# A change to a kernel

A Trainium2 kernel in raw Bass. Each change is traced through the code before it is run; then its result is given, and at the end why.

## The inputs

From the reference program:

~~~python
D_MODEL = 1024
BATCH = 1
SEQ = 2048
DEPTH = 1
N_META = 16
D_SSM = D_MODEL // 2
D_POOL = D_MODEL - D_SSM
SSM_GROUP = 16
SSM_GROUPS = D_SSM // SSM_GROUP
SSM_STATE = 64
POOL_WINDOWS = (2, 4, 8, 16)
POOL_GROUPS = len(POOL_WINDOWS)
POOL_GROUP_DIM = D_POOL // POOL_GROUPS
D_FF = ((8 * D_MODEL // 3 + 255) // 256) * 256
STEP_MIN = 1e-3
STEP_MAX = 1e-1
EPS = 1e-6
_first_inputs = first_inputs
_narrow_inputs = first_inputs
CHUNK = 64
D_MIX = D_MODEL
D_ATT = D_MIX // 2
N_ATT_HEADS = 8
ATT_HEAD_DIM = D_ATT // N_ATT_HEADS
LEFT_CHUNKS = 8
BAND = (LEFT_CHUNKS + 1) * CHUNK
REL_CLIP = 128
D_GLA_V = D_MIX - D_ATT
N_GLA_HEADS = 4
D_GLA_K = D_GLA_V // 2
GLA_HEAD_K = D_GLA_K // N_GLA_HEADS
GLA_HEAD_V = D_GLA_V // N_GLA_HEADS
GLA_LOW_RANK = 16
GLA_TAU = 16.0
D_PLE = 256
LN_EPS = 1e-5
RMS_EPS = 1e-6
DEEPNORM_ALPHA = (2.0 * DEPTH) ** 0.25
DEEPNORM_BETA = (8.0 * DEPTH) ** -0.25
D_IN_PROJ = 4 * D_ATT + 2 * D_GLA_K + 2 * D_GLA_V + GLA_LOW_RANK
def setup_inputs(seed=0):
    out = dict(first_inputs(seed))
    for name, value in second_inputs(seed + 1).items():
        if name != "x":
            out[name + "_2"] = value
    return out
def setup_inputs(seed=0):
    import zlib
    import numpy as np
    out = dict(_drawn_inputs(seed))
    spreads = {}
    factors = {}
    for name, (base, spread) in spreads.items():
        noise = np.random.default_rng([zlib.crc32(name.encode()), seed]).standard_normal(out[name].shape)
        drawn = base * np.exp(spread * noise) if base else spread * noise
        out[name] = __import__('jax').numpy.asarray(drawn.astype(out[name].dtype))
    for name, factor in factors.items():
        out[name] = (out[name] * factor).astype(out[name].dtype)
    return out
~~~

## The kernel

This version passes the check below. Parts that the changes do not touch are left out, as marked.

~~~python
import math
from contextlib import ExitStack
import numpy as np
import concourse.bass as bass
from concourse import mybir
F32 = mybir.dt.float32
F32R = mybir.dt.float32r
U32 = mybir.dt.uint32
ALU = mybir.AluOpType
ACT = mybir.ActivationFunctionType
P = 128
D = 1024
KT = D // P
TOK = 2048
META = 16
NT = TOK // P
CH = 8
NCH = (TOK + META) // CH
MCH = META // CH
G, H, PS = 32, 16, 64
NQ = G // 2
W5 = 512
DFF = 2816
NJ = DFF // P
HALF = TOK // 2
HT = HALF // P
NWIN = 4
EPS = 1e-6
LN_EPS = 1e-5
BAND_T = 5
BAND_W = BAND_T * P
NHEAD = 8
AD = 64
# ... lines 34 to 46 left out
    def up(self):
        self.n += 1
        return self.sem, self.by
class Core:
    def __init__(self, nc, ctx, t):
# ... lines 52 to 54 left out
        self.banks = [ctx.enter_context(nc.psum_tensor(f"bank{i}", [P, 2, W5], F32))
# ... lines 56 to 67 left out
    def events(self, engine, n):
        return [self.event(engine) for _ in range(n)]
    def loads(self, n, queue="sp"):
        return [self.event(queue, 16) for _ in range(n)]
    def stage(self, **programs):
        with self.nc.Block() as block:
            for engine in ("sync", "gpsimd", "scalar", "vector", "tensor"):
                if engine in programs:
                    {"sync": block.sync, "gpsimd": block.gpsimd, "scalar": block.scalar,
                     "vector": block.vector, "tensor": block.tensor}[engine](programs[engine])
        for kind, s in self.held:
            self.idle.setdefault(kind, []).append((s.sem, s.base + s.n * s.by))
        self.held = []
    def sb(self, stack, name, shape, dt=F32, side=None):
        n = self.names[name] = self.names.get(name, 0) + 1
        return stack.enter_context(self.nc.sbuf_tensor(
            name if n == 1 else f"{name}_{n}", shape, dt, side=side))
# ... lines 85 to 87 left out
    def bank(self, i):
        return self.banks[i // 2][:, i % 2, :]
# ... lines 90 to 105 left out
def spread(ap, n):
    return bass.AP(tensor=ap.tensor, offset=ap.offset, ap=[list(x) for x in ap.ap] + [[0, n]])
def low_part(e, lo, src, hi):
    return e.tensor_tensor(lo, src, hi.bitcast(F32), ALU.subtract)
def row_source(c, name, n=D):
    rows = c.t["rows"]
# ... lines 112 to 144 left out
def input_projection(c, u_grp, vT):
    t, bank, ident = c.t, c.bank, c.ident
# ... lines 147 to 149 left out
    with ExitStack() as st:
# ... lines 151 to 203 left out
        def gpsimd(e):
            e.memset(ident[:, :], 0.0).then_inc(*ident_made.up())
            e.wait_ge(*ident_made(1))
            e.affine_select(out=ident[:, :], in_=ident[:, :], compare_op=ALU.not_equal, fill=1.0,
                            base=0, pattern=[[-1, P]], channel_multiplier=1).then_inc(
                *ident_made.up())
            e.wait_ge(*ext_made(2))
            e.dma_start(ext_d[:, :], ext[:, :]).then_inc(*ext_st.up())
            e.wait_ge(*ext_st(1))
            e.dma_start(c.skew[:, :, :], bass.AP(
                tensor=ext_d[:, :].tensor, offset=0,
                ap=[[EXT, NHEAD], [0, P], [1, EXT]])).then_inc(*skew_st.up())
            e.wait_ge(*u_out(1))
            e.dma_start(c.u_meta[:, :], um[0:META, :]).then_inc(*um_st.up())
        def scalar(e):
# ... lines 219 to 240 left out
            for n in range(1, n_all + 1):
# ... lines 242 to 248 left out
                dst, src = um[:, :], bank(2 + 2 * (m % 2))
                if r >= 0:
                    dst = u_grp[:, r // CH, :, r % CH, :]
                    src = src.rearrange("p (g h) -> p g h", h=H)
# ... lines 253 to 255 left out
        def vector(e):
# ... lines 257 to 279 left out
            for n in range(1, n_all + 2):
# ... lines 281 to 296 left out
                if n >= 2:
                    m, r = n - 2, tiles[n - 2]
                    src = bank(6 + m % 2).rearrange("p (j c) -> p j c", j=NWIN)
                    if r < 0:
                        dst, src = vT[:, :, 0:META], src[:, :, 0:META]
                    else:
                        lo = META + (r // CH) * HALF + r % CH
                        dst = vT[:, :, lo:lo + CH * (P - 1) + 1:CH]
# ... lines 305 to 345 left out
        c.stage(sync=sync, gpsimd=gpsimd, scalar=scalar, vector=vector, tensor=tensor)
# ... lines 347 to 359 left out
def ssm_tables(c, tab):
    t, bank, ident = c.t, c.bank, c.ident
    TW = 64
    with ExitStack() as st:
        W = [c.sb(st, f"W{x}", [P, NQ, CH, H]) for x in "ri"]
# ... lines 365 to 386 left out
        def complex_product(tt, outr, outi, xr, xi, yr, yi, tmps_, done=None):
# ... lines 388 to 468 left out
        def vector(e):
# ... lines 470 to 474 left out
            def ready():
# ... lines 476 to 547 left out
        def tensor(e):
            e.wait_ge(*v_made(1))
            for g0 in range(0, G, 8):
# ... lines 551 to 553 left out
                for side in range(2):
                    rows = slice(PS * side, PS * (side + 1))
# ... lines 556 to 571 left out
def ssm_run(c, tab, u_grp, g_tok):
    bank, ident = c.bank, c.ident
    NX1, NS = NCH - 1, NCH - MCH
    with ExitStack() as st:
# ... lines 576 to 579 left out
        S = c.sb(st, "S_ring", [P, 3, 2, NS])
# ... lines 581 to 586 left out
        def gpsimd(e):
            for q in range(NQ):
                i, j = q % 2, q % 3
                c2, s2 = tab["Tc"][:, q, MCH:NCH], tab["Ts"][:, q, MCH:NCH]
                Rr, Ri = R[:, i, 0, 1:NX1], R[:, i, 1, 1:NX1]
                e.wait_ge(*scanned(2 * q + 2))
                if q:
                    e.wait_ge(*s_sum(2 * q))
                for k, (a, b) in enumerate(((Rr, c2), (Ri, s2), (Rr, s2), (Ri, c2))):
                    if k:
                        e.wait_ge(*s_mult(4 * q + k))
                    e.tensor_tensor(zz[:, k, 0:NS], a, b, ALU.mult).then_inc(*s_mult.up())
                e.wait_ge(*s_mult(4 * q + 4))
                if q >= 3:
                    e.wait_ge(*y_mm(q - 2))
                e.tensor_tensor(S[:, j, 0, :], zz[:, 0, :], zz[:, 1, :], ALU.subtract).then_inc(
                    *s_sum.up())
                e.wait_ge(*s_sum(2 * q + 1))
                e.tensor_tensor(S[:, j, 1, :], zz[:, 2, :], zz[:, 3, :], ALU.add).then_inc(
                    *s_sum.up())
        def scalar(e):
            for q in range(NQ + 3):
# ... lines 609 to 621 left out
                if q >= 3:
                    m = q - 3
                    src = bank(1).rearrange("p (g b s h) -> p g b s h", g=2, b=2, s=CH)
# ... lines 625 to 629 left out
        def vector(e):
            for q in range(NQ):
                i, j = q % 2, q % 3
                if q >= 3:
                    e.wait_ge(*y_mm(q - 2))
                e.tensor_copy(U[:, j, :, 0:MCH], um8[:, :, 2 * q:2 * q + 2].rearrange(
                    "p c g -> p g c")).then_inc(*u_meta.up())
                xr, xi = bank(2 + 2 * i)[:, 0:NX1], bank(3 + 2 * i)[:, 0:NX1]
                tc, ts = tab["Tc"][:, q, 1:NCH], tab["Ts"][:, q, 1:NCH]
                z_ = [z[:, k, 0:NX1] for k in range(4)]
                e.wait_ge(*x_mm(q + 1))
                for k, (a, b) in enumerate(((xr, tc), (xi, ts), (xi, tc), (xr, ts))):
                    e.tensor_tensor(z_[k], a, b, ALU.mult).then_inc(*z_mult.up())
                e.wait_ge(*z_mult(4 * q + 2))
                e.tensor_tensor(z_[0], z_[0], z_[1], ALU.add).then_inc(*z_sum.up())
                e.wait_ge(*z_mult(4 * q + 4))
                e.tensor_tensor(z_[2], z_[2], z_[3], ALU.subtract).then_inc(*z_sum.up())
                rho = bass.AP(tensor=tab["rho"][:, :].tensor, offset=tab["rho"][:, q:q + 1].offset,
                              ap=[list(tab["rho"][:, q:q + 1].ap[0]), [0, NX1]])
                e.wait_ge(*z_sum(2 * q + 2))
                if q >= 2:
                    e.wait_ge(*s_mult(4 * (q - 2) + 4))
                for k in range(2):
                    e.tensor_tensor_scan(R[:, i, k, 0:NX1], rho, z_[2 * k], 0.0, ALU.mult,
                                         ALU.add).then_inc(*scanned.up())
        def tensor(e):
            for q in range(NQ + 3):
# ... lines 657 to 672 left out
                if 2 <= q < NQ + 2:
# ... lines 674 to 678 left out
                    for g in range(2):
                        o, rows = bank(6 + g)[:, 0:NS], slice(PS * g, PS * (g + 1))
# ... lines 681 to 694 left out
        c.stage(gpsimd=gpsimd, scalar=scalar, vector=vector, tensor=tensor)
def gate_and_pool(c, g_tok, vT, yT):
    t, bank, ident = c.t, c.bank, c.ident
    L = META + TOK
    with ExitStack() as st:
# ... lines 700 to 713 left out
        def scalar(e):
            for n in range(17):
                k, m = divmod(n, 4)
                if n < 16:
# ... lines 718 to 721 left out
                    dst = yT[:, 4 + k, :].rearrange("d (b s p) -> d b p s", b=2, s=CH)[
# ... lines 723 to 795 left out
        c.stage(sync=sync, scalar=scalar, vector=vector, tensor=tensor)
def w_out_stage(c, yT):
    t, bank = c.t, c.bank
    NX, NB = 3, 7
    with ExitStack() as st:
# ... lines 801 to 835 left out
        def gpsimd(e):
            e.memset(ones[:, :], 1.0).then_inc(*ones_made.up())
        def scalar(e):
            def split_y(n):
                i, src = n % 2, yT[:, :, n * P:(n + 1) * P]
# ... lines 841 to 869 left out
        def vector(e):
            def split_y(n):
                i, src = n % 2, yT[:, :, n * P:(n + 1) * P]
# ... lines 873 to 953 left out
        c.stage(sync=sync, gpsimd=gpsimd, scalar=scalar, vector=vector, tensor=tensor)
class Leaving:
# ... lines 956 to 966 left out
    def events(self):
        c = self.c
        self.h_sq, self.h_root, self.h_n = c.events("act", 3)
        (self.h_gf, self.h_st, self.h_mv, self.h_eps, self.h_var, self.h_rl, self.h_shift,
         self.h_b) = c.events("dve", 8)
        self.h_g, = c.events("pool", 1)
        self.h2_st = c.loads(HT)
    def scalar(self, e, group, ready=None):
# ... lines 975 to 989 left out
    def vector(self, e, group, rows_in):
# ... lines 991 to 1011 left out
        e.reciprocal(self.rl[:, ts_], ss).then_inc(*self.h_rl.up())
# ... lines 1013 to 1015 left out
    def gpsimd(self, e, group):
        acc = self.acc
        for i in range(4 * group, 4 * group + 4):
            e.wait_ge(*self.h_n(i + 1))
            e.tensor_tensor(acc[:, i, :], acc[:, i, :], self.lg[:, :], ALU.mult).then_inc(
                *self.h_g.up())
# ... lines 1022 to 1031 left out
def feed_forward(c, leave, acc):
    t, bank, banks, ident = c.t, c.bank, c.banks, c.ident
    LAST = 2 * NJ - 1
    with ExitStack() as st:
# ... lines 1036 to 1049 left out
        up = t["w_up"][0].rearrange("(k p) f -> p k f", p=P)
# ... lines 1051 to 1054 left out
        scaled, n_low, gu_low, d_low, mult, f_low, added = c.events("dve", 7)
# ... lines 1056 to 1111 left out
        def gpsimd(e):
            leave.gpsimd(e, 0)
            leave.gpsimd(e, 1)
        def scalar(e):
            def turn(half, i):
                for g in range(2):
                    e.wait_ge(*z_turned(16 * half + 2 * i + g + 1))
                    e.activation(n_hi[:, 4 * g:4 * g + 4, i * P:(i + 1) * P],
                                 bank(2 * (i % 2) + g).rearrange("p (j c) -> p j c", j=4),
                                 ACT.Copy).then_inc(*n_high.up())
            def split_gate_up(J):
# ... lines 1123 to 1125 left out
                e.activation(wg_hi[:, J % 2], wst[:, 0:2], ACT.Copy).then_inc(*gu_high.up())
            def split_down(J):
# ... lines 1128 to 1130 left out
                e.activation(wd_hi[:, :], wst[:, 2, :], ACT.Copy).then_inc(*d_high.up())
            def gate_up(J, nh):
# ... lines 1133 to 1139 left out
                e.activation(f_hi[:, J % 2, nh * W5:(nh + 1) * W5], ff[:, nh, :],
                             ACT.Copy).then_inc(*f_high.up())
# ... lines 1142 to 1158 left out
        def vector(e):
            def scale(half, i):
# ... lines 1161 to 1164 left out
                e.scalar_tensor_tensor(z[:, x, :], z[:, x, :], c.rs2[:, r:r + 1], g2[:, :],
                                       ALU.mult, ALU.mult).then_inc(*scaled.up())
# ... lines 1167 to 1173 left out
            def split_gate_up(J):
                e.wait_ge(*gu_high(J + 1))
                low_part(e, wg_lo[:, J % 2], wst[:, 0:2], wg_hi[:, J % 2]).then_inc(*gu_low.up())
            def split_down(J):
                e.wait_ge(*d_high(J + 1))
                low_part(e, wd_lo[:, :], wst[:, 2, :], wd_hi[:, :]).then_inc(*d_low.up())
            def gate_up(J, nh):
# ... lines 1181 to 1186 left out
                low_part(e, f_lo[:, J % 2, cs], ff[:, nh, :], f_hi[:, J % 2, cs]).then_inc(
# ... lines 1188 to 1228 left out
        def tensor(e):
            def turn(half, i):
                e.wait_ge(*scaled(8 * half + i + 1))
# ... lines 1232 to 1255 left out
            def down(J, m):
                i, d, rows = J % 2, pair_of(J, m), slice(m * P, (m + 1) * P)
# ... lines 1258 to 1286 left out
        c.stage(sync=sync, gpsimd=gpsimd, scalar=scalar, vector=vector, tensor=tensor)
BLOCKS = (("v", 1024, W5, "tok"), ("k", 512, W5, "T"), ("q", 0, W5, "T"), ("ag", 1536, W5, "tok"),
          ("gqk", 2048, W5, "T"), ("gv", 2560, W5, "tok"), ("glr", 3584, 16, "T"),
          ("gg", 3072, W5, "tok"))
def project(c, leave):
    t, bank, ident = c.t, c.bank, c.ident
    p = {name: c.scratch("p_" + name, [w, TOK] if kind == "T" else [TOK, w])
         for name, _, w, kind in BLOCKS}
    nb = len(BLOCKS)
    runs = [(half, b) for half in range(2) for b in range(nb)]
    with ExitStack() as st:
# ... lines 1298 to 1334 left out
        def sync(e):
            for what, *at in order():
                if what == "weights":
                    n, = at
                    _, c0, w, _ = BLOCKS[runs[n][1]]
                    for piece in range(4):
                        x, k = piece % 2, 4 * n + piece
                        if k >= 2:
                            e.wait_ge(*w_low(k - 1))
                        e.dma_start(wst[:, x, :, 0:w], wv[:, 2 * piece:2 * piece + 2, c0:c0 + w]
                                    ).then_inc(*w_in[x].up())
                elif what == "leave":
                    leave.store(e, 1, at[0])
                elif what == "tile":
# ... lines 1349 to 1358 left out
        def gpsimd(e):
            for what, *at in order():
                if what == "normalise":
                    leave.gpsimd(e, at[0])
                elif what == "product":
                    n, m = at
                    cnt = behind[n] + m
                    half, b = runs[n]
                    name, _, w, kind = BLOCKS[b]
                    rows = min(w, P) if kind == "T" else P
                    if kind == "tok":
                        dst = p[name][half * HALF + m * P:half * HALF + (m + 1) * P, :]
                    else:
                        cc, t0 = m // 2, half * HALF + m % 2 * W5
                        dst = p[name][cc * P:cc * P + rows, t0:t0 + W5]
                    e.wait_ge(*out(cnt + 1))
                    e.dma_start(dst, o_sb[0:rows, cnt % 4, :]).then_inc(*out_st[cnt % 4].up())
        def scalar(e):
            for what, *at in order():
                if what == "weights":
                    n, = at
                    w = BLOCKS[runs[n][1]][2]
                    for piece in range(4):
                        x, ks = piece % 2, slice(2 * piece, 2 * piece + 2)
                        e.wait_ge(*w_in[x](2 * n + piece // 2 + 1))
                        if n >= 2 and piece == 0:
                            e.wait_ge(*product(behind[n - 1]))
                        e.activation(w_hi[:, n % 2, ks, 0:w], wst[:, x, :, 0:w],
                                     ACT.Copy).then_inc(*w_high.up())
                elif what == "normalise":
                    leave.scalar(e, at[0])
                elif what == "tile":
                    half, i = at
                    for g in range(2):
                        e.wait_ge(*h_turned(16 * half + 2 * i + g + 1))
                        e.activation(hT_hi[:, 4 * g:4 * g + 4, i * P:(i + 1) * P],
                                     bank(6 + g).rearrange("p (j c) -> p j c", j=4),
                                     ACT.Copy).then_inc(*h_high.up())
                elif what == "product":
                    n, m = at
                    cnt = behind[n] + m
                    name, _, w, kind = BLOCKS[runs[n][1]]
                    rows = min(w, P) if kind == "T" else P
# ... lines 1402 to 1405 left out
                    e.activation(o_sb[0:rows, cnt % 4, :], bank(cnt % 6)[0:rows, :],
                                 ACT.Silu if name in ("ag", "gg") else ACT.Copy,
                                 scale=scale).then_inc(*out.up())
        def vector(e):
            for what, *at in order():
                if what == "weights":
                    n, = at
                    w = BLOCKS[runs[n][1]][2]
                    for piece in range(4):
                        ks = slice(2 * piece, 2 * piece + 2)
                        e.wait_ge(*w_high(4 * n + piece + 1))
                        low_part(e, w_lo[:, n % 2, ks, 0:w], wst[:, piece % 2, :, 0:w],
                                 w_hi[:, n % 2, ks, 0:w]).then_inc(*w_low.up())
                elif what == "normalise":
                    leave.vector(e, at[0], None)
                elif what == "leave":
                    leave.shift_out(e, at[0])
                elif what == "tile":
                    half, i = at
                    for g in range(2):
                        ks, cs = slice(4 * g, 4 * g + 4), slice(i * P, (i + 1) * P)
                        e.wait_ge(*h_high(16 * half + 2 * i + g + 1))
                        low_part(e, hT_lo[:, ks, cs], bank(6 + g).rearrange("p (j c) -> p j c", j=4),
                                 hT_hi[:, ks, cs]).then_inc(*h_low.up())
        def tensor(e):
            for what, *at in order():
                if what == "tile":
# ... lines 1433 to 1441 left out
                elif what == "product":
# ... lines 1443 to 1445 left out
                    _, _, w, kind = BLOCKS[b]
# ... lines 1447 to 1452 left out
                    if kind == "tok":
                        ms = slice(m * P, (m + 1) * P)
                        done = contraction(
                            e, bank(cnt % 6), [(hT_hi[:, k, ms], hT_lo[:, k, ms]) for k in range(KT)],
                            [(w_hi[:, i, k, :], w_lo[:, i, k, :]) for k in range(KT)])
                    else:
                        cs, ts_ = (slice(x * y, (x + 1) * y) for x, y in ((m // 2, P), (m % 2, W5)))
                        done = contraction(
                            e, bank(cnt % 6), [(w_hi[:, i, k, cs], w_lo[:, i, k, cs])
                                               for k in range(KT)],
                            [(hT_hi[:, k, ts_], hT_lo[:, k, ts_]) for k in range(KT)])
                    done.then_inc(*product.up())
        c.stage(sync=sync, gpsimd=gpsimd, scalar=scalar, vector=vector, tensor=tensor)
    return p
def band_attention(c, p):
    bank, banks, ident = c.bank, c.banks, c.ident
    c.mix = mix = c.scratch("mix", [TOK, D])
    with ExitStack() as st:
        bias = c.sb(st, "bias", [P, NHEAD, BAND_W])
        q_src = c.sb(st, "q_src", [P, TOK])
        k_src = c.sb(st, "k_src", [P, TOK])
        q_st = c.sb(st, "q_stack", [P, 2, TOK], F32R)
        k_hi = c.sb(st, "k_hi", [P, 2, TOK], F32R)
        k_lo = c.sb(st, "k_lo", [P, 2, TOK], F32R)
        v_src = c.sb(st, "v_src", [P, NT, 2, AD])
        v_hl = c.sb(st, "v_hl", [P, 2, NT, 2, 2, AD], F32R)
        ag = c.sb(st, "ag_sb", [P, 2, NT, P])
        S = c.sb(st, "S_sb", [P, 3, BAND_W])
        E = c.sb(st, "E_sb", [P, 3, BAND_W])
# ... lines 1482 to 1494 stand in the diff
        def geometry(u):
            h, qt = units[u]
            nk = min(qt + 1, BAND_T)
# ... lines 1498 to 1513 stand in the diff
                            *src_in.up())
# ... lines 1515 to 1526 stand in the diff
                e.dma_start(bias[:, h:h + n, :], bass.AP(
                    tensor=c.skew[:, :, :].tensor, offset=P - 1 + h * P * EXT,
                    ap=[[EXT - 1, P], [P * EXT, n], [1, BAND_W]])).then_inc(*bias_in[h].up())
# ... lines 1530 to 1571 stand in the diff
                    e.wait_ge(*maxed(m + 1))
                    if m >= 3:
                        e.wait_ge(*E_turned(m - 2))
                    e.activation(E[:, m % 3, 0:W], S[:, m % 3, 0:W], ACT.Exp, scale=-1.0,
                                 bias=mx[:, m % 8, 0:1],
                                 accum_out=mx[:, m % 8, 1:2]).then_inc(*exped.up())
                if 2 <= u < n_units + 2:
                    m = u - 2
                    W = geometry(m)[4]
                    e.wait_ge(*E_turned(m + 1))
                    if m >= 3:
# ... lines 1583 to 1617 stand in the diff
                    e.wait_ge(*ET_high(m + 1))
                    low_part(e, ET_lo[:, m % 3, 0:W], joined(banks[1 + m % 2], W),
                             ET_hi[:, m % 3, 0:W]).then_inc(*ET_low.up())
                if u < n_units:
                    h, qt, nk, k0, W = geometry(u)
                    if qt == 0:
                        e.wait_ge(*ends(2 if h == 0 else 4))
                    e.wait_ge(*scored(u + 1))
                    if u >= 3:
                        e.wait_ge(*exped(u - 2))
# ... lines 1628 to 1663 stand in the diff
                        w = min(x + W5, W) - x
                        ks = slice(k0 * P + x, k0 * P + x + w)
                        for part, kk in enumerate((k_lo, k_hi)):
                            done = e.matmul(banks[0][:, x // W5, 0:w],
                                            q_st[:, i, qt * P:(qt + 1) * P], kk[:, i, ks],
                                            start=part == 0, stop=part == 1)
                    done.then_inc(*scored.up())
                if 2 <= u < n_units + 2:
                    m = u - 2
                    nk, pb = geometry(m)[2], banks[1 + m % 2]
                    e.wait_ge(*exped(m + 1))
                    if m >= 2:
                        e.wait_ge(*ET_low(m - 1))
                    for j in range(nk):
# ... lines 1678 to 1701 stand in the diff
    NC = TOK // C
    UT = 4
    UC = UT * P // C
    NU = NT // UT
    NA, NS = 3, 6
    mix = c.mix
    units = [(hp, n) for hp in range(2) for n in range(NU)]
    nu, nt = len(units), len(units) * UT
    sc = 1.0 / 16.0
    with ExitStack() as st:
        q, k, L, eL, eN, qf, tmp = (c.sb(st, n, [P, 2, W5]) for n in (
            "gq", "gk", "gL", "eL", "eN", "q_fwd", "g_tmp"))
        reset = c.sb(st, "reset", [P, W5])
        lend = c.sb(st, "lend", [P, 2, UC])
        dec = c.sb(st, "dec", [P, 2, UC])
        v = c.sb(st, "gv_sb", [P, 2, UT, 2 * P])
        gate = c.sb(st, "gg_sb", [P, 2, UT, 2 * P])
        raw = c.sb(st, "o_raw", [P, 2, UT, 2 * P])
        lr_ = c.sb(st, "glr_sb", [16, TOK])
        gw = c.sb(st, "w_gg", [16, 2 * P])
        mask = c.sb(st, "tri", [P, C])
        logs = c.sb(st, "log_sig", [P, 2, TOK])
        lgt = c.sb(st, "g_logit", [P, 2, TOK])
        att = c.sb(st, "g_att", [P, NA, 2, C])
# ... lines 1726 to 1732 left out
        qk_in, v_in, gg_in, w_in, gla_st = (c.loads(2) for _ in range(5))
# ... lines 1734 to 1739 left out
        def at(u):
            hp, n = units[u]
# ... lines 1742 to 1748 left out
        def sync(e):
            def fetch(u):
                hp, n, i = at(u)
                ts_, vs = slice(n * W5, (n + 1) * W5), slice(hp * 2 * P, (hp + 1) * 2 * P)
# ... lines 1753 to 1757 left out
                e.dma_start(v[:, i, :, :], p["gv"][ts_, vs].rearrange("(m p) c -> p m c", p=P)
                            ).then_inc(*v_in[i].up())
# ... lines 1760 to 1771 left out
            for m in range(nt + 2):
                u, m_ = divmod(m, UT)
# ... lines 1774 to 1785 left out
        def gpsimd(e):
            def gates(u):
                hp, n, i = at(u)
                if u == 0:
                    e.wait_ge(*gain_in(1))
                e.wait_ge(*gg_in[i](u // 2 + 1))
                for hh in range(2):
                    o_ = slice(hh * P, (hh + 1) * P)
                    g_ = gn[:, hp * 2 * P + hh * P:hp * 2 * P + (hh + 1) * P]
                    g_ = bass.AP(tensor=g_.tensor, offset=g_.offset,
                                 ap=[list(g_.ap[0]), [0, UT], [1, P]])
                    e.tensor_tensor(gate[:, i, :, o_], gate[:, i, :, o_], g_, ALU.mult).then_inc(
                        *gated.up())
            e.memset(reset[:, :], 1.0).then_inc(*consts.up())
            e.wait_ge(*consts(1))
            e.memset(reset[:, 0:W5:C], 0.0).then_inc(*consts.up())
            e.memset(mask[:, :], 1.0).then_inc(*consts.up())
            for x in range(2):
                e.wait_ge(*consts(3 + x))
                e.affine_select(out=mask[C * x:C * (x + 1), :], in_=mask[C * x:C * (x + 1), :],
                                compare_op=ALU.is_ge, fill=0.0, base=0, pattern=[[1, C]],
                                channel_multiplier=-1).then_inc(*consts.up())
            e.wait_ge(*consts(5))
            for u in range(nu):
                gates(u)
        def scalar(e):
# ... lines 1812 to 1835 left out
            for m in range(nt + 2):
                u, m_ = divmod(m, UT)
                if m < nt:
                    y, ay = m % 2, m % NA
                    for hh in range(2):
# ... lines 1841 to 1843 left out
                        e.activation(att[:, ay, hh, :], bank(((0, 1), (2, 5))[y][hh])[:, C:2 * C],
                                     ACT.Copy).then_inc(*anti.up())
# ... lines 1846 to 1848 left out
                    e.activation(kdT[:, y, :], bank(7)[:, 0:P], ACT.Copy).then_inc(*kdT_out.up())
# ... lines 1850 to 1867 left out
                if kt is not None:
                    pair, k_ = (out_w, kt) if kt < KT else (ple_w, kt - KT)
                    e.wait_ge(*w_in[kt % 2](kt // 2 + 1))
                    e.activation(pair[0][:, k_, :], w_st[:, kt % 2, :], ACT.Copy).then_inc(
                        *w_high.up())
        def vector(e):
# ... lines 1874 to 1877 left out
            def sums(u):
# ... lines 1879 to 1889 left out
                e.tensor_tensor(tmp[:, i, :].rearrange("p (n c) -> p n c", c=C),
                                spread(lend[:, i, :], C),
# ... lines 1892 to 1924 left out
            def finish(u):
# ... lines 1926 to 1930 left out
                e.reciprocal(ssq[:, i], ssq[:, i]).then_inc(*rstd.up())
# ... lines 1932 to 1946 left out
            for m in range(nt + 2):
# ... lines 1948 to 1973 left out
                if kt is not None:
                    pair, k_ = (out_w, kt) if kt < KT else (ple_w, kt - KT)
                    e.wait_ge(*w_high(kt + 1))
                    low_part(e, pair[1][:, k_, :], w_st[:, kt % 2, :], pair[0][:, k_, :]).then_inc(
                        *w_low.up())
        def tensor(e):
# ... lines 1980 to 1985 left out
            for m in range(nt + 2):
# ... lines 1987 to 2009 left out
                if 1 <= m <= nt:
# ... lines 2011 to 2013 left out
                    if w % UT == 0:
                        e.wait_ge(*v_in[i](w // UT // 2 + 1))
# ... lines 2016 to 2050 left out
        c.stage(sync=sync, gpsimd=gpsimd, scalar=scalar, vector=vector, tensor=tensor)
def output_block(c, out_w, ple_w):
    t, bank, ident = c.t, c.bank, c.ident
    KP = 2
    NR = 4
    with ExitStack() as st:
# ... lines 2057 to 2079 left out
        scaled, shifted = c.events("pool", 2)
        m_turned, r_turned, p_turned, wo_mm, ple_mm, gate_mm = c.events("pe", 6)
        def sync(e):
            def fetch(n):
                rows, x = slice(n * P, (n + 1) * P), n % NR
                if n >= 2:
                    e.wait_ge(*m_turned(2 * (n - 2) + 2))
                e.dma_start(mix[:, n % 2, :], c.mix[rows, :]).then_inc(*mix_in[n % 2].up())
# ... lines 2088 to 2091 left out
                e.dma_start(r[:, x, :], c.h2[rows, :]).then_inc(*r_in[x].up())
                if n >= 3:
                    e.wait_ge(*p_turned(n - 2))
                e.dma_start(pin[:, n % 3, :], t["p_2"][0, 0, rows, :]).then_inc(*p_in[n % 3].up())
# ... lines 2096 to 2114 left out
        def gpsimd(e):
            e.wait_ge(*rows_in(3))
            for n in range(NT):
                x = n % NR
                e.wait_ge(*normed(n + 1))
                e.tensor_tensor(r[:, x, :], r[:, x, :], lg[:, :], ALU.mult).then_inc(*scaled.up())
                e.wait_ge(*scaled(n + 1))
                e.tensor_tensor(r[:, x, :], r[:, x, :], lb[:, :], ALU.add).then_inc(*shifted.up())
        def scalar(e):
            def half_high(dst, b, turned, n, g_, done):
                e.wait_ge(*turned(2 * n + g_ + 1))
                e.activation(dst[:, 4 * g_:4 * g_ + 4, :], bank(b).rearrange("p (j c) -> p j c", j=4),
                             ACT.Copy).then_inc(*done.up())
            for g_ in range(2):
                half_high(x_hi, 4 + g_, m_turned, 0, g_, m_high)
            for k in range(KT):
                e.wait_ge(*w_in[k % 2](k // 2 + 1))
                e.activation(g_hi[:, k, :], r[:, 2 + k % 2, :], ACT.Copy).then_inc(*w_high.up())
            for n in range(NT + 1):
                if n >= 1:
# ... lines 2135 to 2137 left out
                    e.activation(p_hi[:, :, :], bank(2)[:, 0:KP * P].rearrange(
                        "p (j c) -> p j c", j=KP), ACT.Copy).then_inc(*p_high.up())
# ... lines 2140 to 2153 left out
        def vector(e):
# ... lines 2155 to 2161 left out
            for k in range(KT):
                e.wait_ge(*w_high(k + 1))
                low_part(e, g_lo[:, k, :], r[:, 2 + k % 2, :], g_hi[:, k, :]).then_inc(*w_low.up())
# ... lines 2165 to 2270 left out
        c.stage(sync=sync, gpsimd=gpsimd, scalar=scalar, vector=vector, tensor=tensor)
# ... lines 2272 to 2318 left out
~~~

## The check

Each version is built for the chip and then run in the instruction-level simulator with its race detector on. The run must end, and the outputs must be finite and agree with the reference within bounds. A version can fail by a data race, a semaphore race, a deadlock, NaN or inf, wrong values, a read of memory that it has not written, or a refusal by the build. The simulator fills memory that was never written with NaN and refuses most reads of bytes that still belong to an earlier tile.

## Change 1, to the kernel above

~~~diff
--- before.py
+++ after.py
@@ -1482,13 +1482,14 @@
         ET_hi = c.sb(st, "ET_hi", [P, 3, BAND_W], F32R)
         ET_lo = c.sb(st, "ET_lo", [P, 3, BAND_W], F32R)
         o = c.sb(st, "att_sb", [P, 2, NT, P])
-        lo_half = c.sb(st, "lo_half", [P, 2, AD])
-        mx = c.sb(st, "mx", [P, 8, 3])
+        lo_half = c.sb(st, "lo_half", [P, 2, 4, AD])
+        mx = c.sb(st, "mx", [P, 8, 2])
+        rc = c.sb(st, "rc", [P, 2, 4])
         src_in, v_in = c.loads(2)
         ag_in, bias_in, att_st = c.loads(2), c.loads(2), c.loads(2)
-        k_high, q_high, v_high, exped, ET_high = c.events("act", 5)
-        (k_low, q_low, v_low, ends, maxed, ET_low, recip, halved, summed, att_out) = c.events(
-            "dve", 10)
+        high0, exped, ET_high, halved = c.events("act", 4)
+        low0, ends, maxed, ET_low, recip, summed, scaled = c.events("dve", 7)
+        k_high, q_high, v_high, k_low, q_low, v_low, att_out = c.events("pool", 7)
         scored, E_turned, valued = c.events("pe", 3)
         units = [(h, qt) for h in range(NHEAD) for qt in range(NT)]
         n_units = len(units)
@@ -1498,16 +1499,23 @@
             return h, qt, nk, qt + 1 - nk, nk * P
         def joined(pb, W):
             return pb[:, :, :].rearrange("p a b -> p (a b)")[:, 0:W]
+        n_groups = n_units // 4
         def step(u):
             h, qt = units[u] if u < n_units else (NHEAD, 0)
             if h + 1 >= NHEAD:
                 return None, None
             return h + 1 if qt == 2 else None, (h + 1, qt - 4) if qt >= 4 else None
+        def k_split(h, n):
+            return (low0(3 * n + 2),) if h == 0 else (k_low(4 * h + n - 3), q_low(4 * h + n - 3))
+        def v_split(hp, n):
+            return low0(3 * n + 3) if hp == 0 else v_low(4 * hp + n - 3)
+        def src_free(h):
+            return low0(11) if h == 0 else q_low(4 * h)
         def sync(e):
             def load_head(h):
                 rows = slice(h * AD, (h + 1) * AD)
                 if h:
-                    e.wait_ge(*q_low(4 * h))
+                    e.wait_ge(*src_free(h - 1))
                 for name, buf in (("q", q_src), ("k", k_src)):
                     for x in range(2):
                         e.dma_start(buf[AD * x:AD * (x + 1), :], p[name][rows, :]).then_inc(
@@ -1515,12 +1523,12 @@
                 if h % 2 == 0:
                     hp, cs = h // 2, slice(h * AD, (h + 2) * AD)
                     if hp:
-                        e.wait_ge(*v_low(4 * hp))
+                        e.wait_ge(*v_split(hp - 1, 3))
                     e.dma_start(v_src[:, :, :, :].rearrange("p m h c -> p m (h c)"),
                                 p["v"][:, cs].rearrange("(m p) c -> p m c", p=P)).then_inc(
                         *v_in.up())
                     if hp >= 2:
-                        e.wait_ge(*att_out(16 * (2 * (hp - 2) + 2)))
+                        e.wait_ge(*att_out(8 * (hp - 2) + 8))
                     e.dma_start(ag[:, hp % 2, :, :], p["ag"][:, cs].rearrange(
                         "(m p) c -> p m c", p=P)).then_inc(*ag_in[hp % 2].up())
             def load_bias(h, n):
@@ -1530,42 +1538,29 @@
             load_head(0)
             load_bias(0, 1)
             load_bias(1, NHEAD - 1)
-            for u in range(n_units + 4):
+            for u in range(n_units + 8):
                 head, _ = step(u)
                 if head is not None:
                     load_head(head)
-                if u >= 4 and (u - 4) % 32 == 31:
-                    hp = (u - 4) // 32
-                    e.wait_ge(*att_out(u - 3))
+                if u >= 8 and (u - 8) % 32 == 31:
+                    hp = (u - 8) // 32
+                    e.wait_ge(*att_out(8 * hp + 8))
                     e.dma_start(mix[:, hp * P:(hp + 1) * P].rearrange("(m p) c -> p m c", p=P),
                                 o[:, hp % 2, :, :]).then_inc(*att_st[hp % 2].up())
             for x in range(2):
                 e.wait_ge(*att_st[x](2))
         def scalar(e):
-            def split(h, piece):
-                what, n = divmod(piece, 4)
-                i, ns, hp = h % 2, slice(n * W5, (n + 1) * W5), h // 2
-                if what < 2:
-                    if piece == 0:
-                        e.wait_ge(*src_in(4 * h + 4))
-                        if h >= 2:
-                            e.wait_ge(*scored(16 * (h - 1)))
-                    dst, src, done = ((k_hi, k_src, k_high), (q_st, q_src, q_high))[what]
-                    e.activation(dst[:, i, ns], src[:, ns], ACT.Copy).then_inc(*done.up())
-                elif h % 2 == 0:
-                    ms = slice(4 * n, 4 * n + 4)
-                    if n == 0:
-                        e.wait_ge(*v_in(hp + 1))
-                        if hp >= 2:
-                            e.wait_ge(*valued(16 * (2 * (hp - 2) + 2)))
-                    e.activation(v_hl[:, hp % 2, ms, :, 0, :], v_src[:, ms, :, :],
-                                 ACT.Copy).then_inc(*v_high.up())
-            for piece in range(12):
-                split(0, piece)
-            for u in range(n_units + 4):
-                _, piece = step(u)
-                if piece:
-                    split(*piece)
+            def split_first(n):
+                ns, ms = slice(n * W5, (n + 1) * W5), slice(4 * n, 4 * n + 4)
+                e.wait_ge(*src_in(4))
+                e.activation(k_hi[:, 0, ns], k_src[:, ns], ACT.Copy).then_inc(*high0.up())
+                e.activation(q_st[:, 0, ns], q_src[:, ns], ACT.Copy).then_inc(*high0.up())
+                e.wait_ge(*v_in(1))
+                e.activation(v_hl[:, 0, ms, :, 0, :], v_src[:, ms, :, :], ACT.Copy).then_inc(
+                    *high0.up())
+            for n in range(4):
+                split_first(n)
+            for u in range(n_units + 5):
                 if 1 <= u <= n_units:
                     m = u - 1
                     W = geometry(m)[4]
@@ -1583,35 +1578,76 @@
                         e.wait_ge(*valued(m - 2))
                     e.activation(ET_hi[:, m % 3, 0:W], joined(banks[1 + m % 2], W),
                                  ACT.Copy).then_inc(*ET_high.up())
-        def vector(e):
+                if u >= 8 and u % 4 == 0:
+                    g = u // 4 - 2
+                    e.wait_ge(*valued(4 * g + 4))
+                    if g >= 2:
+                        e.wait_ge(*scaled(g - 1))
+                    e.activation(lo_half[:, g % 2, :, :], bank(6 + g % 2).rearrange(
+                        "p (m c) -> p m c", m=4)[:, :, AD:P], ACT.Copy).then_inc(*halved.up())
+        def gpsimd(e):
             def split(h, piece):
-                what, n = divmod(piece, 4)
+                n, what = divmod(piece, 3)
                 i, ns, hp, low = h % 2, slice(n * W5, (n + 1) * W5), h // 2, slice(AD, P)
                 if what == 0:
-                    e.wait_ge(*k_high(4 * h + n + 1))
+                    e.wait_ge(*src_in(4 * h + 4))
+                    if n == 0 and h >= 2:
+                        e.wait_ge(*scored(16 * (h - 1)))
+                    e.tensor_copy(k_hi[:, i, ns], k_src[:, ns]).then_inc(*k_high.up())
+                    e.wait_ge(*k_high(4 * h + n - 3))
                     low_part(e, k_lo[:, i, ns], k_src[:, ns], k_hi[:, i, ns]).then_inc(*k_low.up())
                 elif what == 1:
-                    e.wait_ge(*q_high(4 * h + n + 1))
+                    e.tensor_copy(q_st[:, i, ns], q_src[:, ns]).then_inc(*q_high.up())
+                    e.wait_ge(*q_high(4 * h + n - 3))
                     low_part(e, q_st[low, i, ns], q_src[low, ns], q_st[low, i, ns]).then_inc(
                         *q_low.up())
+                    e.wait_ge(*q_low(4 * h + n - 3))
                 elif h % 2 == 0:
                     ms = slice(4 * n, 4 * n + 4)
-                    e.wait_ge(*v_high(4 * hp + n + 1))
+                    if n == 0:
+                        e.wait_ge(*v_in(hp + 1))
+                        if hp >= 2:
+                            e.wait_ge(*valued(16 * (2 * (hp - 2) + 2)))
+                    e.tensor_copy(v_hl[:, hp % 2, ms, :, 0, :], v_src[:, ms, :, :]).then_inc(
+                        *v_high.up())
+                    e.wait_ge(*v_high(4 * hp + n - 3))
                     low_part(e, v_hl[:, hp % 2, ms, :, 1, :], v_src[:, ms, :, :],
                              v_hl[:, hp % 2, ms, :, 0, :]).then_inc(*v_low.up())
+            for u in range(n_units + 5):
+                _, piece = step(u)
+                if piece:
+                    split(*piece)
+                if u >= 8 and u % 4 == 0:
+                    g = u // 4 - 2
+                    h, qt = units[4 * g]
+                    hp, i, rows = h // 2, h // 2 % 2, slice(AD * (h % 2), AD * (h % 2 + 1))
+                    if h % 2 == 0 and qt == 0:
+                        e.wait_ge(*ag_in[i](hp // 2 + 1))
+                        if hp >= 2:
+                            e.wait_ge(*att_st[i](hp // 2))
+                    e.wait_ge(*scaled(g + 1))
+                    e.tensor_tensor(o[:, i, qt:qt + 4, rows], lo_half[:, g % 2, :, :],
+                                    ag[:, i, qt:qt + 4, rows], ALU.mult).then_inc(*att_out.up())
+        def vector(e):
+            def split_first(n):
+                ns, ms, low = slice(n * W5, (n + 1) * W5), slice(4 * n, 4 * n + 4), slice(AD, P)
+                e.wait_ge(*high0(3 * n + 1))
+                low_part(e, k_lo[:, 0, ns], k_src[:, ns], k_hi[:, 0, ns]).then_inc(*low0.up())
+                e.wait_ge(*high0(3 * n + 2))
+                low_part(e, q_st[low, 0, ns], q_src[low, ns], q_st[low, 0, ns]).then_inc(*low0.up())
+                e.wait_ge(*high0(3 * n + 3))
+                low_part(e, v_hl[:, 0, ms, :, 1, :], v_src[:, ms, :, :],
+                         v_hl[:, 0, ms, :, 0, :]).then_inc(*low0.up())
             def end_bands(h, n):
                 e.wait_ge(*bias_in[h](1))
                 e.memset(bias[0:64, h:h + n, BAND_W - 64:BAND_W], -NEG).then_inc(*ends.up())
                 e.memset(bias[64:P, h:h + n, 0:64], -NEG).then_inc(*ends.up())
-            for piece in range(12):
-                split(0, piece)
+            for n in range(4):
+                split_first(n)
             end_bands(0, 1)
-            for u in range(n_units + 4):
+            for u in range(n_units + 5):
                 if u == NT - 1:
                     end_bands(1, NHEAD - 1)
-                _, piece = step(u)
-                if piece:
-                    split(*piece)
                 if 3 <= u < n_units + 3:
                     m = u - 3
                     W = geometry(m)[4]
@@ -1628,36 +1664,33 @@
                     e.tensor_tensor_reduce(
                         S[:, u % 3, 0:W], joined(banks[0], W), bias[:, h, BAND_W - W:BAND_W], 1.0,
                         3e38, ALU.add, ALU.min, mx[:, u % 8, 0:1]).then_inc(*maxed.up())
-                if 2 <= u < n_units + 2:
-                    m = u - 2
-                    e.wait_ge(*exped(m + 1))
-                    e.reciprocal(mx[:, m % 8, 2:3], mx[:, m % 8, 1:2]).then_inc(*recip.up())
-                if u >= 4:
-                    m = u - 4
-                    h, qt, nk, k0, W = geometry(m)
-                    hp, y, pb = h // 2, m % 2, bank(6 + m % 2)
-                    i, rows = hp % 2, slice(AD * (h % 2), AD * (h % 2 + 1))
-                    e.wait_ge(*valued(m + 1))
-                    e.tensor_copy(lo_half[:, y, :], pb[:, AD:P]).then_inc(*halved.up())
-                    e.wait_ge(*halved(m + 1))
-                    e.tensor_tensor(lo_half[:, y, :], lo_half[:, y, :], pb[:, 0:AD],
-                                    ALU.add).then_inc(*summed.up())
-                    e.wait_ge(*summed(m + 1))
-                    if h % 2 == 0 and qt == 0:
-                        e.wait_ge(*ag_in[i](hp // 2 + 1))
-                        if hp >= 2:
-                            e.wait_ge(*att_st[i](hp // 2))
-                    e.scalar_tensor_tensor(
-                        o[:, i, qt, rows], lo_half[:, y, :], mx[:, m % 8, 2:3], ag[:, i, qt, rows],
-                        ALU.mult, ALU.mult).then_inc(*att_out.up())
+                if 5 <= u and u % 4 == 1 and u // 4 <= n_groups:
+                    g = u // 4 - 1
+                    e.wait_ge(*exped(4 * g + 4))
+                    if g >= 2:
+                        e.wait_ge(*scaled(g - 1))
+                    e.reciprocal(rc[:, g % 2, :], mx[:, 4 * (g % 2):4 * (g % 2) + 4, 1]).then_inc(
+                        *recip.up())
+                if u >= 8 and u % 4 == 0:
+                    g = u // 4 - 2
+                    half = lo_half[:, g % 2, :, :]
+                    e.wait_ge(*halved(g + 1))
+                    if g >= 2:
+                        e.wait_ge(*att_out(g - 1))
+                    e.tensor_tensor(half, half, bank(6 + g % 2).rearrange(
+                        "p (m c) -> p m c", m=4)[:, :, 0:AD], ALU.add).then_inc(*summed.up())
+                    e.wait_ge(*summed(g + 1))
+                    e.wait_ge(*recip(g + 1))
+                    e.tensor_tensor(half, half, spread(rc[:, g % 2, :], AD), ALU.mult).then_inc(
+                        *scaled.up())
         def tensor(e):
             for u in range(n_units + 4):
                 if u < n_units:
                     h, qt, nk, k0, W = geometry(u)
                     i = h % 2
-                    if qt == 0:
-                        e.wait_ge(*k_low(4 * h + 4))
-                        e.wait_ge(*q_low(4 * h + 4))
+                    if qt % 4 == 0:
+                        for ready in k_split(h, qt // 4):
+                            e.wait_ge(*ready)
                     if u:
                         e.wait_ge(*maxed(u))
                     for x in range(0, W, W5):
@@ -1678,24 +1711,24 @@
                         done = e.transpose(pb[:, j // 4, (j % 4) * P:(j % 4 + 1) * P],
                                            E[:, m % 3, j * P:(j + 1) * P], ident[:, :])
                     done.then_inc(*E_turned.up())
-                if u >= 4:
+                if 4 <= u:
                     m = u - 4
                     h, qt, nk, k0, W = geometry(m)
-                    hp, x = h // 2, m % 3
+                    hp, x, g = h // 2, m % 3, m // 4
                     e.wait_ge(*ET_low(m + 1))
-                    if h % 2 == 0 and qt == 0:
-                        e.wait_ge(*v_low(4 * hp + 4))
-                    if m >= 2:
-                        e.wait_ge(*summed(m - 1))
+                    if h % 2 == 0 and qt % 4 == 0:
+                        e.wait_ge(*v_split(hp, qt // 4))
+                    if m % 4 == 0 and g >= 2:
+                        e.wait_ge(*summed(g - 1))
                     for j in range(nk):
                         for half in (ET_lo, ET_hi):
                             done = e.matmul(
-                                bank(6 + m % 2)[:, 0:P], half[:, x, j * P:(j + 1) * P],
+                                bank(6 + g % 2)[:, m % 4 * P:(m % 4 + 1) * P], half[:, x, j * P:(j + 1) * P],
                                 v_hl[:, hp % 2, k0 + j, h % 2, :, :].rearrange("p a c -> p (a c)"),
                                 start=j == 0 and half is ET_lo,
                                 stop=j == nk - 1 and half is ET_hi)
                     done.then_inc(*valued.up())
-        c.stage(sync=sync, scalar=scalar, vector=vector, tensor=tensor)
+        c.stage(sync=sync, gpsimd=gpsimd, scalar=scalar, vector=vector, tensor=tensor)
 def gated_linear_attention(c, p, out_w, ple_w):
     t, bank, banks, ident = c.t, c.bank, c.banks, c.ident
     C = 64
~~~

### Trace

1. The diff, hunk by hunk.
 - Declarations: `lo_half` becomes [P,2,4,AD], `mx` loses column 2, `rc` [P,2,4] is new. Events are reassigned: act `high0, exped, ET_high, halved`; dve `low0 ... scaled`; pool `k_high ... att_out`.
 - Helpers: `n_groups`, `k_split`, `v_split`, `src_free`.
 - sync: waits for reloading `k_src`/`q_src`/`v_src`/`ag`, and a store loop of `n_units + 8` trips.
 - scalar: head 0 split, plus the group step that copies bank 6/7 columns AD:P to `lo_half`.
 - gpsimd (new): splits for later heads, and the product into `o`.
 - vector: head 0 low parts, the grouped reciprocal into `rc`, the grouped sum and scaling.
 - tensor: waits per quarter head; four units share one bank of 6/7.
 - stage: gpsimd added.

2. Counts. There are 8 heads by 16 tiles, so `n_units` = 128 and `n_groups` = 32. The group step runs at `u >= 8 and u % 4 == 0`, `g = u // 4 - 2`. With `range(n_units + 5)`, u ends at 132, so g runs 0..31. The reciprocal runs at u = 5, 9, ..., 129, giving g = 0..31 under `u // 4 <= n_groups`. Tensor ends at u = 131, m = 127, and `valued(128)` serves g = 31. All groups are covered.

3. Head 0 splits. ACT increments `high0` k, q, v per n; DVE waits 3n+1, 3n+2, 3n+3 and increments `low0` in the same order. `k_split(0,n)` is `low0(3n+2)`, which implies k and q of piece n. `src_free(0)` = `low0(11)` is the last q part. `v_split(0,3)` = `low0(12)`. The numbers agree.

4. Later heads on gpsimd. `step` gives pieces 0..11 of head h+1 at qt 4..15; `divmod(piece, 3)` yields n = 0..3 and k, q, v in turn. For h=1, n=0, `k_high(4 * h + n - 3)` is 1, the first increment. For h=7, n=3 it is 28, and 7 heads of 4 pieces give 28. For v at hp=1, n=0 the value is 1; at hp=3, n=3 it is 12. Is a buffer overwritten early? `k_hi`/`q_st` of slot h%2 wait `scored(16 * (h - 1))`, the last score of head h-2, and `v_hl` waits on `valued` of pair hp-2. The k, q and v operands are all SBUF, so gpsimd may touch them; the Trainium skill's PSUM page bars it only from PSUM. `q_low(4 * h)` frees both sources, since the k parts were read before. These hold.

5. Does tensor use keys before they are split? At qt = 4..7 the keys reach tile qt at most, in piece 1, and `qt % 4 == 0` waits for piece qt//4 of both k and q. Values follow `v_split(hp, qt // 4)` on even heads; the odd head finds the pair complete. Closed.

6. PSUM sharing. Units 4g..4g+3 write columns 0, 128, 256, 384 of `bank(6 + g % 2)`. Each chain starts with `start=j == 0 and half is ET_lo`. The PSUM page says that such a start clears bits over the bank, not data. The chains run one after another, so a finished chain keeps its sums. Reuse at group g waits `summed(g - 1)`, the sum of group g-2, which itself waited `halved(g - 1)`. ACT reads after `valued(4 * g + 4)`; DVE reads after `halved(g + 1)`. No two engines meet in the bank.

7. `mx` and `rc`. The reciprocal of g waits `exped(4 * g + 4)` and reads slots 4*(g%2)..+3. Exp of unit 4g+8 overwrites slot 4g%8 after `maxed(4g+9)`, which DVE issues at u = 4g+8, behind the reciprocal at 4g+5; DVE is a strict FIFO. `rc[:, g % 2]` is rewritten after `scaled(g - 1)`, the last reader for g-2. `spread` gives [P,4,64], matching `half`. Closed.

8. `lo_half[:, g % 2]`. Its users for one group are, in order: ACT copy (`halved`), DVE sum and scaling (`scaled`), gpsimd `e.tensor_tensor(o[:, i, qt:qt + 4, rows], lo_half[:, g % 2, :, :], ...)` (`att_out`). The last reader is gpsimd. Does the first writer of group g wait for gpsimd's read of group g-2? ACT has `if g >= 2: e.wait_ge(*scaled(g - 1))`, which covers DVE's scaling of g-2 only. The gpsimd read starts on that same `scaled` value: for group 0 it waits `scaled(1)`, and ACT's write for group 2 into slot 0 also waits `scaled(1)`. DVE has `e.wait_ge(*att_out(g - 1))`, but after `e.wait_ge(*halved(g + 1))`, so it comes after ACT's write.

9. Can another chain order them? Take g = 2, ACT at u = 16, needing `att_out(1)`.
 - Through DVE: ACT's latest input from DVE is `maxed(16)`, from DVE u = 15. DVE's group step at u = 12 is g = 1, with no `att_out` wait. The first, `att_out(1)`, is at u = 16, g = 2, behind `halved(3)`.
 - In the middle, g = 10, slot 0: DVE up to u = 47 has passed group 9, which waited `att_out(8)`; the needed value is `att_out(9)`. It is one short.
 - Through tensor: it hears gpsimd by `k_low`/`q_low`/`v_low`. For g = 2, tensor has reached unit 15 at most and waits only on `low0`. For g = 10, at most unit 47, the latest wait is head 2 piece 3: its k and q come at gpsimd u = 29 and 30, its v at u = 31, while the read of group 8 is at u = 40. None covers it.
 - Through sync: `att_out(8)` guards only the store, and reaches no ACT wait in time.
 So the write and the read have no order between them.

10. Other places: `o` slot reuse waits `att_st[i](hp // 2)` at hp >= 2; `ag` reload waits `att_out(8 * (hp - 2) + 8)`, eight groups per pair. The store at u = 39 + 32hp waits `att_out(8 * hp + 8)`. No wait cycle appears: gpsimd's group at u needs DVE's group at the same u, which needs only an older `att_out`.

11. Forecast: counts, splits and the PSUM bank should hold. The fault is the ACT copy into `lo_half[:, g % 2]` against gpsimd's read of group g-2, unordered from g = 2. In time they usually lie far apart, so values would probably be right, but a race detector that follows semaphores should report it. A data race is expected.

Verdict before the run: it fails with a data race (chance of passing: 7 in 100).

### Result

The version failed with a data race.

~~~text
RaceCondition: Single-core race (core 0)
WRITE(lo_half) without proper synchronization with prior op READ(lo_half) which is Pool instruction #368, but this WRITE is only synchronized with Pool instructions through #363.
Prior Instruction I-19930 :  PL TensorTensor wait:S[dve_step23]>=99 out=[dt.float32@att_sb_set:[[4096, 128], [128, 4], [1, 64]]] in=[dt.float32@lo_half_set:[[512, 128], [1, 256]], dt.float32@ag_sb_set:[[4096, 128], [128, 4], [1, 64]]] op=AluOpType.mult  update:S[pool_step63]++1
Current Instruction I-20368 : ACT Activation wait:S[dve_step23]>=99 out=[dt.float32@lo_half_set:[[512, 128], [1, 256]]] in=[dt.float32@bank3_set+64:[[1024, 128], [128, 4], [1, 64]], 0, 1, 0] func=ActivationFunctionType.Copy  update:S[act_step13]++1
~~~

## Trying a fix

Step 8 found it: Pool's `TensorTensor` #368 and the ACT copy both wait `dve_step23>=99`, so neither orders the other, and ACT knows Pool only through #363. ACT must wait `att_out(g - 1)`, before the write; that count also covers `scaled(g - 1)`.

~~~diff
--- before.py
+++ after.py
@@ -1583,5 +1583,5 @@
                     e.wait_ge(*valued(4 * g + 4))
                     if g >= 2:
-                        e.wait_ge(*scaled(g - 1))
+                        e.wait_ge(*att_out(g - 1))
                     e.activation(lo_half[:, g % 2, :, :], bank(6 + g % 2).rearrange(
                         "p (m c) -> p m c", m=4)[:, :, AD:P], ACT.Copy).then_inc(*halved.up())
~~~

Pool increments `att_out` once per group, so count g-1 means that group g-2 has been read. ACT at u = 4g+8 then waits for Pool at u = 4g, which needs only DVE and ACT steps of that same older u, so no wait cycle is expected. `rc`, `mx`, `o` and the bank pair keep their own waits. The main risk is a second race, hidden until now, in the later-head splits. Chance of passing: 88 in 100.

The patched version passed the check.

The patched version passed, so the run confirms that the missing `att_out` wait was the race and the check met no second fault behind it; it was not run on a chip. The patch cures the fault. The overlap that it forbids, of ACT's copy with Pool's product two groups earlier in the same slot, was the fault itself. In the forecast "needs only DVE and ACT steps" is false: Pool waits on `ag_in` and `att_st` too, and its splits on `src_in` and `scored`.

## Why change 1 failed

A reuse wait protects a slot from its last reader if the event that it counts comes after that reader has completed: the reader's own event, or one ordered behind it. Before the change DVE copied, summed and multiplied `lo_half` itself, and its own waits on `halved` and `summed` of the unit in between put each reuse behind the last read. DVE's `att_out(g - 1)` comes behind `halved(g + 1)`, after the write. The Trainium skill's architecture page says that engines run in parallel and unsynced access to one memory is a real hazard. Values on a chip could be wrong if Pool lags, for instance on `ag_in`; not run.

The trace in hindsight. The forecast was right, and steps 8 and 9 decided it.

Step 9 has false words. "For g = 2, tensor has reached unit 15 at most and waits only on `low0`": ACT at u = 16 waits `E_turned(15)`, issued after tensor scored unit 16, which waited `k_low(1)` and `q_low(1)`. Pool issues these at u = 4 and 5, before group 0's read at u = 8, so that read is still uncovered. "For g = 10, at most unit 47, the latest wait is head 2 piece 3": unit 48 is reached, with head 3 piece 0, `q_low(9)`, issued by Pool at u = 37. Group 8's read at u = 40 is still uncovered. "`att_out(8)` guards only the store" is false too: at hp = 2 the `ag` reload waits `att_out(8 * (hp - 2) + 8)`, the same count, though this gives ACT no earlier order.

In step 10 "needs only an older `att_out`" is false: DVE's group step waits `halved` and `recip` as well. The patched version's pass shows that these close no cycle.

Step 11's "usually lie far apart" was a guess, not run. The failing run settles the missing order only.

To carry over. When a buffer's last reader moves to another engine, check that the next writer's waits put it behind that reader's completion, by the reader's own event or by one ordered after it. The event that releases the reader is not enough.
